# A change to a kernel

A Trainium2 kernel in Tile. Each change is traced through the code before it is run; then its result is given, and at the end why.

## The inputs

From the reference program:

~~~python
D_MODEL = 1024
BATCH = 1
SEQ = 512
DEPTH = 2
A_WIDTH = D_MODEL // 2
A_GROUPS = 4
A_GROUP_DIM = A_WIDTH // A_GROUPS
CHUNK = 128
B_WIDTH = D_MODEL // 2
B_HEAD_DIM = 64
B_HEADS = B_WIDTH // B_HEAD_DIM
DILATED_PATTERNS = ((128, 1), (512, 4), (2048, 16))
Q_BLOCK = 128
ROPE_THETA = 10000.0
AB_IN = 2 * A_WIDTH + 3 * B_WIDTH
CONV_WIDTH = 31
FFN_DIM = 2816
FFN_CONV_WIDTH = 3
EPS = 1e-6
NEG = -1e30
N_EVEN = (DEPTH + 1) // 2
N_ODD = DEPTH // 2
kernel_name = "hybrid_gmlp_dilated_conformer_convffn"
_drawn_inputs = setup_inputs
def setup_inputs(seed: int = 0) -> dict:
    key = jax.random.key(seed)
    ks = jax.random.split(key, 32)
    D, F = D_MODEL, FFN_DIM
    def nrm(k, shape, scale):
        return jax.random.normal(k, shape, jnp.float32) * scale
    start = jax.random.randint(ks[2], (BATCH, 1), 0, 1024, dtype=jnp.int32)
    positions = (start + jnp.arange(SEQ, dtype=jnp.int32)[None, :]).astype(jnp.int32)
    return {
        "x": nrm(ks[0], (BATCH, SEQ, D), 1.0),
        "c": nrm(ks[1], (BATCH, D), 1.0),
        "positions": positions,
        "ada_w": nrm(ks[3], (DEPTH, D, 6 * D), 0.5 * D ** -0.5),
        "ada_b": nrm(ks[4], (DEPTH, 6 * D), 0.01),
        "norm_mix_g": 1.0 + nrm(ks[5], (DEPTH, D), 0.02),
        "norm_ffn_g": 1.0 + nrm(ks[6], (DEPTH, D), 0.02),
        "ab_w_in": nrm(ks[7], (N_EVEN, D, AB_IN), D ** -0.5),
        "a_vnorm_g": 1.0 + nrm(ks[8], (N_EVEN, A_GROUPS, A_GROUP_DIM), 0.02),
        "a_spatial_w": nrm(ks[9], (N_EVEN, A_GROUPS, CHUNK, CHUNK), CHUNK ** -0.5),
        "a_spatial_b": 1.0 + nrm(ks[10], (N_EVEN, A_GROUPS, CHUNK), 0.1),
        "b_q_norm_g": 1.0 + nrm(ks[11], (N_EVEN, B_HEAD_DIM), 0.02),
        "b_k_norm_g": 1.0 + nrm(ks[12], (N_EVEN, B_HEAD_DIM), 0.02),
        "ab_w_out": nrm(ks[13], (N_EVEN, A_WIDTH + B_WIDTH, D), (A_WIDTH + B_WIDTH) ** -0.5),
        "conv_pw1_w": nrm(ks[14], (N_ODD, D, 2 * D), D ** -0.5),
        "conv_pw1_b": nrm(ks[15], (N_ODD, 2 * D), 0.01),
        "conv_dw_w": nrm(ks[16], (N_ODD, CONV_WIDTH, D), CONV_WIDTH ** -0.5),
        "conv_dw_b": nrm(ks[17], (N_ODD, D), 0.01),
        "conv_ln_g": 1.0 + nrm(ks[18], (N_ODD, D), 0.02),
        "conv_ln_b": nrm(ks[19], (N_ODD, D), 0.01),
        "conv_pw2_w": nrm(ks[20], (N_ODD, D, D), D ** -0.5),
        "conv_pw2_b": nrm(ks[21], (N_ODD, D), 0.01),
        "ffn_up_w": nrm(ks[22], (DEPTH, D, 2 * F), D ** -0.5),
        "ffn_dw_w": nrm(ks[23], (DEPTH, FFN_CONV_WIDTH, 2 * F), FFN_CONV_WIDTH ** -0.5),
        "ffn_dw_b": nrm(ks[24], (DEPTH, 2 * F), 0.01),
        "ffn_down_w": nrm(ks[25], (DEPTH, F, D), F ** -0.5),
    }
def setup_inputs(seed=0):
    import zlib
    import numpy as np
    out = dict(_drawn_inputs(seed))
    spreads = {}
    factors = {'ada_b': 3.629,
     'norm_mix_g': 8.0,
     'norm_ffn_g': 6.445,
     'a_vnorm_g': 8.0,
     'a_spatial_b': 3.448,
     'b_q_norm_g': 8.0,
     'b_k_norm_g': 8.0,
     'conv_pw1_b': 64.0,
     'conv_dw_b': 64.0,
     'conv_ln_g': 64.0,
     'conv_ln_b': 64.0,
     'conv_pw2_b': 64.0,
     'ffn_dw_b': 24.868}
    for name, (base, spread) in spreads.items():
        noise = np.random.default_rng([zlib.crc32(name.encode()), seed]).standard_normal(out[name].shape)
        drawn = base * np.exp(spread * noise) if base else spread * noise
        out[name] = __import__('jax').numpy.asarray(drawn.astype(out[name].dtype))
    for name, factor in factors.items():
        out[name] = (out[name] * factor).astype(out[name].dtype)
    return out
~~~

## The kernel

This version passes the check below. Parts that the changes do not touch are left out, as marked.

~~~python
from contextlib import ExitStack
import numpy as np
import concourse.bass as bass
import concourse.tile as tile
from concourse import mybir
from concourse.masks import make_identity
from concourse._compat import with_exitstack
F32 = mybir.dt.float32
F32R = mybir.dt.float32r
I32 = mybir.dt.int32
AF = mybir.ActivationFunctionType
ALU = mybir.AluOpType
AX = mybir.AxisListType
PSUM = bass.MemoryType.PSUM
P = 128
D = 1024
KT = 8
S = 512
TT = 4
F = 2816
FT = 22
EPS = 1e-6
# ... lines 23 to 28 stand in the diff
        m, e = np.frexp(v)
        q = float(np.ldexp(np.round(np.ldexp(m, bits)), int(e) - bits))
        out.append(q)
        v = v - q
    return out
@with_exitstack
def body(ctx, tc, x, c, positions, ada_w, ada_b, norm_mix_g, norm_ffn_g, ab_w_in, a_vnorm_g,
         a_spatial_w, a_spatial_b, b_q_norm_g, b_k_norm_g, ab_w_out, conv_pw1_w, conv_pw1_b,
         conv_dw_w, conv_dw_b, conv_ln_g, conv_ln_b, conv_pw2_w, conv_pw2_b, ffn_up_w, ffn_dw_w,
         ffn_dw_b, ffn_down_w, mtab, invf, out):
    nc = tc.nc
    V, A, PE = nc.vector, nc.scalar, nc.tensor
    cp = ctx.enter_context(tc.tile_pool(name="cp", bufs=1))
    wp = ctx.enter_context(tc.tile_pool(name="wp", bufs=3))
# ... lines 43 to 49 stand in the diff
        return f"{s}_{cnt[0]}"
    def slot(dt=F32, shape=None, name="t"):
        return tp.tile(shape or [P, S], dt, tag="t", name=nm(name))
    def small(n, name="s", dt=F32):
        return sp.tile([P, n], dt, tag=f"s{n}", name=nm(name))
    def psum(shape=None, name="ps"):
        return pp.tile(shape or [P, S], F32, tag="ps", name=nm(name))
    dp = ctx.enter_context(tc.tile_pool(name="dp", bufs=1, space=bass.MemoryType.DRAM))
    ydr = [dp.tile([P + 1, YW], F32, name=f"yd{i}") for i in range(2)]
    ident = cp.tile([P, P], F32, name="ident")
    make_identity(nc, ident)
    ones = cp.tile([P, P], F32, name="ones")
    V.memset(ones, 1.0)
    def as_rows(ap):
        nd = len(ap.shape)
        if nd == 1:
            return ap.rearrange("(k p) -> k p", p=P)
        if nd == 2:
            return ap.rearrange("a (k p) -> (a k) p", p=P)
        return ap.rearrange("a b (k p) -> (a b k) p", p=P)
    groups = [
# ... lines 71 to 80 left out
    colt = {}
    staged = []
    def load_rows(g):
        tot = 0
        n = len(staged)
        st = slot(shape=[P, 4, P], name="st") if n % 4 == 0 else staged[-1][3]
        spans = []
        for name, ap in g:
            r = as_rows(ap)
            m = r.shape[0]
            nc.sync.dma_start(st[tot:tot + m, n % 4, :], r)
            spans.append((name, tot, m))
            tot += m
        staged.append((st[:tot, n % 4, :], spans, tot, st))
    def cols(i):
        st, spans, tot, _ = staged[i]
        ps = psum([P, P], "cps")
        PE.transpose(ps[:, :tot], st, ident[:tot, :tot])
        t = cp.tile([P, tot], F32, name=nm("cols"))
        V.tensor_copy(t, ps[:, :tot])
        for name, o, n in spans:
            colt[name] = t[:, o:o + n]
    def rsqrt_cols(dst, v, n):
        hi = small(n, "ri", I32)
        V.tensor_scalar(hi, v.bitcast(I32), 1, None, op0=ALU.logical_shift_right)
# ... lines 106 to 110 left out
        for it in range(3):
# ... lines 112 to 115 left out
            yn = dst if it == 2 else small(n, "rn")
            V.scalar_tensor_tensor(yn, w, 1.5, y, op0=ALU.add, op1=ALU.mult)
            y = yn
    def bcast(cols, n):
        dg = slot(shape=[P, n, P], name="dg")
        V.tensor_tensor(dg, ident[:, None, :].to_broadcast([P, n, P]),
                        cols[:, :, None].to_broadcast([P, n, P]), op=ALU.mult)
        ps = psum([P, n * P], "bc")
        PE.matmul(ps, ones, dg.rearrange("p a b -> p (a b)"), start=True, stop=True)
        return ps
    def hsl(ap, h):
        return ap if h is None else ap[:, h * 256:(h + 1) * 256]
    def split(src):
        hi = slot(F32R, name="hi")
        lo = slot(F32R, name="lo")
        A.activation(hi, src, AF.Copy)
        V.tensor_tensor(lo, src, hi.bitcast(F32), op=ALU.subtract)
        return hi, lo
    def mm3(ps, l, r, start, stop):
        PE.matmul(ps, l[0], r[0], start=start, stop=False)
# ... lines 136 to 142 stand in the diff
        r = []
        for i in range(FT // 2):
            r += [(ffn_up_w[l], 0, KT, (i * 256,), 256), (ffn_up_w[l], 0, KT, (F + i * 256,), 256)]
        for c in range(4):
            r += [(ffn_down_w[l], k0, nk, (c * 256,), 256) for k0, nk in ((0, 8), (8, 8), (16, 6))]
        return r
    stream += ffn_stream(0)
    stream += [(conv_pw1_w[0], 0, KT, (D + c * P, c * P), P) for c in range(KT)]
    stream += [(conv_pw2_w[0], 0, KT, (c * 256,), 256) for c in range(4)]
    stream += ffn_stream(1)
    raws, parts = [], []
    def pull_raw():
        w2d, k0, nk, cs, w = stream[len(raws)]
        raw = wp.tile([P, KT, 256], F32, tag="raw", name=nm("raw"))
        wv = w2d.rearrange("(k p) n -> p k n", p=P)
        for i, c0 in enumerate(cs):
            nc.sync.dma_start(raw[:, :nk, i * w:(i + 1) * w], wv[:, k0:k0 + nk, c0:c0 + w])
        raws.append((raw, nk))
    def pull_split():
        raw, nk = raws[len(parts)]
        res = []
        for a in range(0, nk, 4):
            n = min(4, nk - a)
            hi = wp.tile([P, 4, 256], F32R, tag="whi", bufs=4, name=nm("whi"))
            lo = wp.tile([P, 4, 256], F32R, tag="wlo", bufs=4, name=nm("wlo"))
            A.activation(hi[:, :n, :], raw[:, a:a + n, :], AF.Copy)
            V.tensor_tensor(lo[:, :n, :], raw[:, a:a + n, :], hi.bitcast(F32)[:, :n, :], op=ALU.subtract)
            res += [(hi[:, i, :], lo[:, i, :]) for i in range(n)]
        parts.append(res)
# ... lines 172 to 180 left out
    def gemm_fm(ws, acts, m, ps, first=True, last=True, h=None, ks=None):
        ks = range(len(ws)) if ks is None else ks
        for k in ks:
            w = tuple(t[:, m * P:(m + 1) * P] for t in ws[k])
            mm3(hsl(ps, h), w, tuple(hsl(t, h) for t in acts[k]), first and k == ks[0], last and k == ks[-1])
    def gemm_tm2(ws, acts, u, ps, ks, first, last):
        for t in range(2):
            tt = 2 * u + t
            for k in ks:
                a = tuple(q[:, tt * P:(tt + 1) * P] for q in acts[k])
                mm3(ps[:, t, :], a, ws[k], first and k == ks[0], last and k == ks[-1])
    def behind_dve():
        ins = next(i for i in reversed(nc.cur_bb.bb.instructions) if i.engine == mybir.EngineType.DVE)
        return tc.issue_after(ins)
    due = []
    now = [0]
    def later(n, f):
        cnt[0] += 1
        due.append((now[0] + n, cnt[0], f))
    def tick():
        now[0] += 1
        while True:
            ready = sorted(d for d in due if d[0] <= now[0])
            if not ready:
                break
# ... lines 206 to 239 stand in the diff
            for v in range(2):
                for e in range(2):
                    r = 2 * v + e
                    PE.matmul(ps[32 * r:32 * r + 32, :], cst[:, k + e, :], ra[v][k // 2][:, e, :],
                              start=(k == 0), stop=(k == KT - 2), tile_position=(0, 32 * r))
        row = slot(shape=[P, 256], name="adar")
        A.activation(row, ps, AF.Copy)
        return row
    def blk_cols(b, row):
        tps = psum([P, 2, P], "adT")
        for q in range(2):
            PE.transpose(tps[:, q, :], row[:, q * P:(q + 1) * P], ident)
        s4 = small(4, "ads")
        V.tensor_reduce(s4.rearrange("p (v q) -> p v q", v=2),
                        tps.rearrange("p q (v e z) -> p v q e z", v=2, e=2)[:, :, :, :, 0], axis=AX.X, op=ALU.add)
# ... lines 255 to 296 stand in the diff
        if k % 2:
# ... lines 298 to 303 stand in the diff
    var0 = small(TT, "var")
# ... lines 305 to 409 stand in the diff
        def cols():
            tps = psum([P, 2, P], "adT")
            for b in range(2):
                PE.transpose(tps[:, b, :], row[:, b * P:(b + 1) * P], ident)
            o = 48 * l + 8 * v
            V.tensor_tensor(mod[l][v].rearrange("p (r b) -> p r b", b=2),
                            tps.rearrange("p b (r z) -> p r b z", z=32)[:, :, :, 0],
                            colt["adab"][:, o:o + 8].rearrange("p (r b) -> p r b", b=2), op=ALU.add)
        later(1, cols)
    def ada_dve(l, v):
        acc = None
# ... lines 421 to 427 stand in the diff
                else:
                    V.scalar_tensor_tensor(acc, raw, cact[:, k:k + 1], acc, op0=ALU.mult, op1=ALU.add)
            if k < KT - 1:
                yield
        def red():
            ps = psum([P, 256], "adps")
            for r in range(4):
                PE.matmul(ps[32 * r:32 * r + 32, :], ones[:, 0:32], acc[:, r * 256:(r + 1) * 256],
                          start=True, stop=True, tile_position=(0, 32 * r))
            ada_finish(l, v, ps)
        later(2, red)
        yield
    def ada_rest():
        for l, v in [(0, v) for v in range(2, 6)] + [(1, v) for v in range(6)]:
            yield from ada_dve(l, v)
    ada_it = ada_rest()
    def ada_step(n=1):
        for _ in range(n):
            next(ada_it, None)
    qkT, rq, vt, ybs, van, yas = {}, {}, {}, {}, {}, {}
    def qk_post(name, ch, pss):
# ... lines 449 to 464 left out
        cc, sw = rot[name]
        rots = []
        for u in range(2):
# ... lines 468 to 472 left out
            for t in range(2):
                tt = 2 * u + t
# ... lines 475 to 482 left out
            rots.append(o)
        def tr():
            for pr in range(2):
                ps = psum(name="qkps")
                for tt in range(TT):
                    o = (tt % 2) * 256 + pr * P
                    PE.transpose(ps[:, tt * P:(tt + 1) * P], rots[tt // 2][:, o:o + P], ident)
                t = slot(name=f"{name}T")
                A.activation(t, ps, AF.Copy)
                qkT[name, ch * 2 + pr] = t
        return tr
    def v_post(ch, pss):
        for u in range(2):
            vt[ch, u] = slot(shape=[P, 2, 256], name="v")
            A.activation(vt[ch, u], pss[u], AF.Copy)
    ypair = {}
    def head(hd):
        pr, b = hd // 2, (hd % 2) * 64
        ch, off = pr // 2, (hd % 4) * 64
        den = small(TT, "den")
# ... lines 503 to 508 stand in the diff
            s3 = psum(name="s3")
            for i, s in ((0, s02[:, 0:P]), (1, s1), (2, s02[:, P:S]), (3, s3)):
                n = (i + 1) * P
                PE.matmul(s, qT[b:b + 64, i * P:(i + 1) * P], kT[b:b + 64, :n], start=True, stop=True)
            for i, s in ((0, s02[:, 0:P]), (1, s1), (2, s02[:, P:S]), (3, s3)):
                n = (i + 1) * P
                p = slot(shape=[P, n], name="p")
                V.tensor_tensor_reduce(p, s, mt[:, 384 - i * P:], scale=-1.0, scalar=3e38, op0=ALU.add,
                                       op1=ALU.min, accum_out=nmx[:, i:i + 1])
                A.activation(p, p, AF.Exp, bias=nmx[:, i:i + 1], scale=-1.0, accum_out=den[:, i:i + 1])
                pt[i] = p
            rd = small(TT, "rden")
# ... lines 521 to 524 left out
        def trans():
            t0 = psum(name="pT0")
            t13 = psum(name="pT13")
            t2 = psum([P, 256], "pT2")
            dst = {0: t0, 1: t13[:, 0:384], 2: t2, 3: t13[:, 384:S]}
# ... lines 530 to 533 left out
            A.activation(s0, t0, AF.Copy)
            s13 = slot(name="pt13")
            A.activation(s13, t13, AF.Copy)
            s2 = slot(shape=[P, 256], name="pt2")
            A.activation(s2, t2, AF.Copy)
            pts.update({0: s0, 1: s13[:, 0:384], 2: s2, 3: s13[:, 384:S]})
        def pv():
            if hd % 2 == 0:
                ypair[pr] = pts
                return
            y = psum(name="y")
            for j in range(TT):
                for e, p in ((0, ypair[pr]), (1, pts)):
                    o = off - 64 + 64 * e
                    PE.matmul(y[64 * e:64 * e + 64, j * P:], vt[ch, j // 2][:, j % 2, o:o + 64], p[j],
                              start=(j == 0), stop=(j == TT - 1))
            ybs[pr] = split(y)
        return scores, trans, pv
    def heads(hs, t0):
# ... lines 553 to 560 stand in the diff
    later(3, trq)
    later(4, trk)
    heads(range(0, 4), 5)
    wps = {}
    def wst_():
        ps = psum([P, 4, P], "wps")
        for g in range(4):
            PE.transpose(ps[:, g, :], wsr[:, g, :], ident)
        t = slot(shape=[P, 4, P], name="wst")
        V.tensor_copy(t, ps)
# ... lines 571 to 579 stand in the diff
            gemm_tm2(ws, h0, u, ps, range(KT), True, True)
            pss.append(ps)
            if u == 1:
# ... lines 583 to 594 stand in the diff
                vg = slot(shape=[P, 2, 256], name="van")
                A.activation(vg, pss[u], AF.Gelu)
                st = small(24, "bst")
                mv = small(8, "bmv")
                for q in range(4):
                    V.bn_stats(st[:, q * 6:(q + 1) * 6], vg[:, q // 2, (q % 2) * P:(q % 2 + 1) * P])
                    V.bn_aggr(mv[:, 2 * q:2 * q + 2], st[:, q * 6:(q + 1) * 6])
                ve = small(4, "bve")
                V.tensor_scalar_add(ve, mv.rearrange("p (g a) -> p g a", a=2)[:, :, 1], EPS)
                r = small(4, "brs")
                rsqrt_cols(r, ve, 4)
                for q in range(4):
                    sl = vg[:, q // 2, (q % 2) * P:(q % 2 + 1) * P]
# ... lines 608 to 618 stand in the diff
            for tt in range(TT):
                PE.matmul(fps[:, tt, :], van[tt, ch][:, m * P:(m + 1) * P], wps[0][:, g, :], start=True, stop=True)
# ... lines 621 to 633 stand in the diff
            self.t = slot(name="ssum")
            self.new = {0: True, 1: True}
            self.h = [(slot(F32R, name="hhi"), slot(F32R, name="hlo")) for _ in range(KT)] if False else [None] * KT
            self.amod = None
        def add(self, k, h=None):
            new = self.new[h or 0]
            for q in ((0, 1) if h is None else (h,)):
                self.new[q] = False
            if new:
                A.activation(hsl(self.t, h), hsl(xs[k], h), AF.Square)
            else:
                sq = slot(shape=[P, S if h is None else 256], name="sq")
                A.activation(sq, hsl(xs[k], h), AF.Square)
                V.tensor_tensor(hsl(self.t, h), hsl(self.t, h), sq, op=ALU.add)
        def rows(self, h):
            ps = psum([P, 2], "vps")
            for i in range(2):
                tt = 2 * h + i
                PE.matmul(ps[:, i:i + 1], self.t[:, tt * P:(tt + 1) * P], ones[:, 0:1], start=True, stop=True)
            v = small(2, "var")
            V.tensor_scalar(v, ps, 1.0 / D, EPS, op0=ALU.mult, op1=ALU.add)
            self.r = small(2, "rstd")
            rsqrt_cols(self.r, v, 2)
        def make(self, h):
            rps = bcast(self.r, 2)
            if self.amod is None:
                self.amod = small(KT, "amod")
                V.scalar_tensor_tensor(self.amod, mod[self.l][self.v_sc], 1.0, self.g, op0=ALU.add, op1=ALU.mult)
            for k in range(KT):
                self.h[k] = h_tile(self.l, k, self.amod, self.sh, rps, h, self.h[k])
    def resid(ps, l, v, k, h=None):
        V.scalar_tensor_tensor(hsl(xs[k], h), hsl(ps, h), mod[l][v][:, k:k + 1], hsl(xs[k], h), op0=ALU.mult,
                               op1=ALU.add)
    def proj_out(acts, l, nrm, order):
# ... lines 668 to 674 stand in the diff
                gemm_fm(ws, acts, m, ps, ks=order)
                resid(ps, l, 2, k)
                nrm.add(k)
                tick()
        w2 = [next_w(), next_w()]
        pss = [psum() for _ in range(4)]
        for h in range(2):
            for q in range(4):
                gemm_fm(w2[q // 2], acts, q % 2, pss[q], h=h, ks=order)
                resid(pss[q], l, 2, 4 + q, h)
                nrm.add(4 + q, h)
                if h == 1 and q == 1:
                    nrm.rows(0)
                if h == 1 and q == 3:
                    nrm.make(0)
                if q % 2:
                    tick()
    nrm = Norm(0, 3, 4, "nfg")
    ys = [yas[g] for g in range(4)] + [ybs[p] for p in range(4)]
# ... lines 694 to 699 left out
    def start_halves(nrm, nch):
        ws = [next_w() for _ in range(nch)]
        pss = [psum() for _ in range(2 * nch)]
# ... lines 703 to 713 left out
    def conv_ffn(l, nrm, nxt):
        def conv3(ps, m):
            acc = slot(name="acc")
            A.activation(acc, ps, AF.Identity, bias=colt["fdb"][:, 44 * l + m:44 * l + m + 1],
                         scale=fdw(l, 2, m))
# ... lines 719 to 722 left out
        pss = start_halves(nrm, 2)
        for i in range(FT // 2):
            sa = []
            for half in range(2):
                ws = next_w() if i else None
# ... lines 728 to 744 left out
        for ch in range(4):
            pss = [psum(), psum()] if ch < 3 or nxt is None else None
            ks3 = ((0, 8), (8, 8), (16, 6))
            if ch < 3 or nxt is None:
                for k0, nk in ks3:
                    ws = next_w()
# ... lines 751 to 758 left out
            else:
                ws = next_w()
                pss = [[psum([P, 256]) for m in range(2)] for h in range(2)]
# ... lines 762 to 831 left out
    def conf_post(k, pg, pa):
        sg = slot(name="sg")
        A.activation(sg, pg, AF.Sigmoid, bias=colt["pw1b"][:, 8 + k:9 + k])
# ... lines 835 to 840 left out
        src = yd[1:P + 1]
# ... lines 842 to 854 left out
        A.activation(xs[k], xs[k], AF.Identity, bias=gb2[:, k:k + 1])
# ... lines 856 to 874 left out
    pss = start_halves(nrm1, 2)
    for k in range(KT):
        if k < 2:
            pg, pa = pss[2 * k:2 * k + 2]
        else:
            ws = next_w()
# ... lines 881 to 888 left out
    for tt in range(TT):
# ... lines 890 to 900 left out
        V.tensor_tensor(z, z, mups, op=ALU.subtract)
        V.tensor_tensor(z, z, rps, op=ALU.mult)
        A.activation(z, z, AF.Silu, scale=colt["lng"][:, k:k + 1], bias=colt["lnb"][:, k:k + 1])
# ... lines 904 to 919 left out
def kernel(**inputs):
# ... lines 921 to 924 left out
    mtab, invf = _consts()
    named = [(n, np.ascontiguousarray(inputs[n])) for n in _INS] + [("mtab", mtab), ("invf", invf)]
    for name, a in named:
        arrays[f"in_{name}_dram"] = a
        args.append(nc.dram_tensor(f"in_{name}_dram", a.shape, mybir.dt.from_np(a.dtype),
                                   kind="ExternalInput").ap())
    args.append(nc.dram_tensor("out_0_dram", (1, S, D), F32, kind="ExternalOutput").ap())
# ... lines 932 to 935 left out
~~~

## The check

Each version is built for the chip and then run in the instruction-level simulator with its race detector on. The run must end, and the outputs must be finite and agree with the reference within bounds. A version can fail by a data race, a semaphore race, a deadlock, NaN or inf, wrong values, a read of memory that it has not written, or a refusal by the build. The simulator fills memory that was never written with NaN and refuses most reads of bytes that still belong to an earlier tile. Tile gives a tile its slot at its first write; tiles of one tag take their slots in the order in which the code first writes them, while other ready work may be reordered; a deadlock over slots is found when the kernel is built.

## Change 1, to the kernel above

~~~diff
--- before.py
+++ after.py
@@ -23,6 +23,8 @@
 INV_2PI = 0.15915494309189535
 NQ = (4, 4, 4, 4, 4, 4, 4, 4)
 YW = 516
+ADA_LATE = 0
+HEAD_EARLY = 300
 def _pieces(v, n, bits=12):
     out = []
     for _ in range(n):
@@ -43,7 +45,7 @@
     tp = ctx.enter_context(tc.tile_pool(name="tp", bufs=55))
     sp = ctx.enter_context(tc.tile_pool(name="sp", bufs=4))
     pp = ctx.enter_context(tc.tile_pool(name="pp", bufs=8, space=PSUM))
-    ctx.enter_context(tc.manual_schedule(engines={mybir.EngineType.PE}))
+    ctx.enter_context(tc.manual_schedule(engines={mybir.EngineType.PE, mybir.EngineType.DVE}))
     cnt = [0]
     def nm(s):
         cnt[0] += 1
@@ -136,7 +138,7 @@
         PE.matmul(ps, l[0], r[1], start=False, stop=False)
         PE.matmul(ps, l[1], r[0], start=False, stop=stop)
     stream = []
-    for c0 in (1280, 1792, 2304, 512, 768, 0, 256):
+    for c0 in (0, 1280, 1792, 2304, 512, 768, 256):
         stream.append((ab_w_in[0], 0, KT, (c0,), 256))
     stream += [(ab_w_out[0], 0, KT, (c * 256,), 256) for c in range(4)]
     def ffn_stream(l):
@@ -206,34 +208,44 @@
             d = ready[0]
             due.remove(d)
             d[2]()
-    load_rows(groups[0])
-    cols(0)
-    cact = cp.tile([P, KT], F32, name="cact")
-    A.activation(cact, colt["c"], AF.Silu)
-    cst = cp.tile([P, KT, 32], F32, name="cst")
-    V.memset(cst, 0.0)
-    V.tensor_copy(cst[:, :, 0], cact)
-    xin = [[slot(name="xin") for _ in range(2)] for _ in range(TT)]
-    for tt in range(TT):
-        for h in range(2):
-            nc.sync.dma_start(xin[tt][h], x[0, tt * P:(tt + 1) * P, h * S:(h + 1) * S])
+    def h_tile(l, k, amod, sh, rows, h=None, into=None):
+        n = S if h is None else 256
+        t = slot(shape=[P, n], name="ht")
+        V.scalar_tensor_tensor(t, hsl(xs[k], h), amod[:, k:k + 1], rows, op0=ALU.mult, op1=ALU.mult)
+        hi, lo = into or (slot(F32R, name="hhi"), slot(F32R, name="hlo"))
+        A.activation(hsl(hi, h), t, AF.Identity, bias=sh[:, k:k + 1])
+        V.scalar_tensor_tensor(hsl(lo, h), t, sh[:, k:k + 1], hsl(hi.bitcast(F32), h), op0=ALU.add,
+                               op1=ALU.subtract)
+        return hi, lo
+    E = mybir.EngineType
+    in_order = tc.manual_schedule(engines={E.DVE, E.Activation, E.SP})
+    in_order.__enter__()
     adav = [ada_w[l].rearrange("(k p) n -> p k n", p=P) for l in range(2)]
     mod = [[cp.tile([P, KT], F32, name=f"mod{l}_{v}") for v in range(6)] for l in range(2)]
     winv = ab_w_in[0].rearrange("(k p) n -> p k n", p=P)
-    def blk_load(b):
-        ra = []
-        for v in (1, 0):
-            ts_ = [slot(shape=[P, 2, 256], name="adaw") for _ in range(4)]
-            for i, t in enumerate(ts_):
-                nc.sync.dma_start(t, adav[0][:, 2 * i:2 * i + 2, v * D + b * 256:v * D + (b + 1) * 256])
-            ra.append(ts_)
-        rw = []
+    wraw = [wp.tile([P, KT, 256], F32, tag="raw", name=nm("raw")) for _ in range(3)]
+    raws0 = len(wraw)
+    def blk_load(b, between=()):
+        between = list(between)
+        ra = ([], [])
+        n = 0
+        def load(dst, src):
+            nonlocal n
+            nc.sync.dma_start(dst, src)
+            n += 1
+            if n % 2 == 0 and between:
+                between.pop(0)()
+        for i in range(4):
+            for j, v in enumerate((1, 0)):
+                t = slot(shape=[P, 2, 256], name="adaw")
+                load(t, adav[0][:, 2 * i:2 * i + 2, v * D + b * 256:v * D + (b + 1) * 256])
+                ra[j].append(t)
         for ch in range(3):
-            t = slot(shape=[P, 2, 256], name="braw")
             c0 = 1024 + ch * 512
-            nc.sync.dma_start(t, winv[:, 2 * b:2 * b + 2, c0:c0 + 256])
-            rw.append(t)
-        return ra, rw
+            load(wraw[ch][:, 2 * b:2 * b + 2, :], winv[:, 2 * b:2 * b + 2, c0:c0 + 256])
+        for f in between:
+            f()
+        return ra
     def blk_ada(b, ra):
         ps = psum([P, 256], "adps")
         for k in range(0, KT, 2):
@@ -255,42 +267,39 @@
         for i, v in enumerate((1, 0)):
             V.tensor_tensor(mod[0][v][:, 2 * b:2 * b + 2], s4[:, 2 * i:2 * i + 2],
                             colt["adab"][:, 8 * v + 2 * b:8 * v + 2 * b + 2], op=ALU.add)
-    def blk_w(rw):
-        res = []
-        for t in rw:
-            hi = wp.tile([P, 2, 256], F32R, tag="whi", bufs=4, name=nm("whi"))
-            lo = wp.tile([P, 2, 256], F32R, tag="wlo", bufs=4, name=nm("wlo"))
-            A.activation(hi, t, AF.Copy)
-            V.tensor_tensor(lo, t, hi.bitcast(F32), op=ALU.subtract)
-            res.append((hi, lo))
-        return res
-    blk = [blk_load(0)]
+    xin = [[slot(name="xin") for _ in range(2)] for _ in range(TT)]
+    rows0 = list(groups[0])
+    xl = [(tt, h) for h in range(2) for tt in range(TT)]
+    st0 = slot(shape=[P, 4, P], name="st")
+    tot, spans0 = 0, []
+    for i, (tt, h) in enumerate(xl):
+        nc.sync.dma_start(xin[tt][h], x[0, tt * P:(tt + 1) * P, h * S:(h + 1) * S])
+        if i % 2 and rows0:
+            name, ap = rows0.pop(0)
+            r = as_rows(ap)
+            nc.sync.dma_start(st0[tot:tot + r.shape[0], 0, :], r)
+            spans0.append((name, tot, r.shape[0]))
+            tot += r.shape[0]
+    staged.append((st0[:tot, 0, :], spans0, tot, st0))
     posr = sp.tile([TT, P], I32, tag="posr", bufs=1, name="posr")
-    nc.sync.dma_start(posr, positions.rearrange("b (t p) -> (b t) p", p=P))
     fr = sp.tile([P, 32], F32, tag="invf", bufs=1, name="fr")
-    nc.sync.dma_start(fr, bass.AP(tensor=invf.tensor, offset=invf.offset, ap=[[0, P], [1, 32]]))
-    gbs = {}
+    gbs = {name: sp.tile([P, 64], F32, tag=f"gb{name}", bufs=1, name=f"gb{name}") for name in ("q", "k")}
+    smalls = [lambda: nc.sync.dma_start(posr, positions.rearrange("b (t p) -> (b t) p", p=P)),
+              lambda: nc.sync.dma_start(fr, bass.AP(tensor=invf.tensor, offset=invf.offset, ap=[[0, P], [1, 32]]))]
     for name, g in (("q", b_q_norm_g), ("k", b_k_norm_g)):
-        gbs[name] = sp.tile([P, 64], F32, tag=f"gb{name}", bufs=1, name=f"gb{name}")
-        nc.sync.dma_start(gbs[name], bass.AP(tensor=g.tensor, offset=g.offset, ap=[[0, P], [1, 64]]))
-    mt = slot(name="mtab")
-    nc.sync.dma_start(mt, mtab)
-    for g in groups[1:]:
-        load_rows(g)
-    wsr = slot(shape=[P, 4, P], name="wsr")
-    nc.sync.dma_start(wsr, a_spatial_w[0].rearrange("g t s -> t g s"))
-    nc.gpsimd.affine_select(out=wsr, in_=wsr, pattern=[[0, 4], [-1, P]], compare_op=ALU.is_ge,
-                            fill=0.0, base=0, channel_multiplier=1)
-    sbb = slot(shape=[P, 4, P], name="sbb")
-    sb = a_spatial_b
-    nc.sync.dma_start(sbb.rearrange("p a b -> p (a b)"),
-                        bass.AP(tensor=sb.tensor, offset=sb.offset, ap=[[0, P], [1, 4 * P]]))
+        smalls.append(lambda name=name, g=g: nc.sync.dma_start(
+            gbs[name], bass.AP(tensor=g.tensor, offset=g.offset, ap=[[0, P], [1, 64]])))
+    blk = [blk_load(0, smalls), blk_load(1)]
     ss0 = small(TT * 2, "ss0")
-    for tt in range(TT):
-        for h in range(2):
-            A.activation(slot(name="junk"), xin[tt][h], AF.Square, accum_out=ss0[:, tt * 2 + h:tt * 2 + h + 1])
     xs = [cp.tile([P, S], F32, name=f"x{k}") for k in range(KT)]
-    for k in range(KT):
+    def square(tt, h):
+        dst = ss0[:, tt * 2 + h:tt * 2 + h + 1]
+        if tt % 2:
+            V.tensor_tensor_reduce(slot(name="junk"), xin[tt][h], xin[tt][h], scale=1.0, scalar=0.0, op0=ALU.mult,
+                                   op1=ALU.add, accum_out=dst)
+        else:
+            A.activation(slot(name="junk"), xin[tt][h], AF.Square, accum_out=dst)
+    def x_fm(k):
         ps = psum()
         for tt in range(TT):
             PE.transpose(ps[:, tt * P:(tt + 1) * P], xin[tt][k // 4][:, (k % 4) * P:(k % 4 + 1) * P], ident)
@@ -298,6 +307,19 @@
             V.tensor_copy(xs[k], ps)
         else:
             A.activation(xs[k], ps, AF.Copy)
+    cact = cp.tile([P, KT], F32, name="cact")
+    cst = cp.tile([P, KT, 32], F32, name="cst")
+    V.memset(cst, 0.0)
+    A.activation(cact, ones[:, :KT], AF.Silu)
+    for tt in range(TT):
+        square(tt, 0)
+    for k in range(4):
+        x_fm(k)
+    for tt in range(TT):
+        square(tt, 1)
+    cols(0)
+    A.activation(cact, colt["c"], AF.Silu)
+    V.tensor_copy(cst[:, :, 0], cact)
     ssv = ss0.rearrange("p (t h) -> p t h", h=2)
     v0 = small(TT, "v0")
     V.tensor_tensor(v0, ssv[:, :, 0], ssv[:, :, 1], op=ALU.add)
@@ -305,105 +327,164 @@
     V.tensor_scalar(var0, v0, 1.0 / D, EPS, op0=ALU.mult, op1=ALU.add)
     r0 = small(TT, "rstd")
     rsqrt_cols(r0, var0, TT)
+    for k in range(4, KT):
+        x_fm(k)
+    row = blk_ada(0, blk[0])
     r0ps = bcast(r0, TT)
-    r0s = slot(name="r0")
-    A.activation(r0s, r0ps, AF.Copy)
-    row = blk_ada(0, blk[0][0])
-    posf = sp.tile([TT, P], F32, tag="posf", bufs=1, name="posf")
-    V.tensor_copy(posf, posr)
-    pps = psum([P, TT], "pos")
-    PE.transpose(pps, posf, ident[:TT, :TT])
-    posc = small(TT, "posc")
-    V.tensor_copy(posc, pps)
-    blk_cols(0, row)
-    NA = TT * 32
-    def rt(name, dt=F32):
-        return slot(dt, [P, NA], name)
-    ang = rt("ang")
-    V.tensor_tensor(ang.rearrange("p (t e) -> p t e", t=TT), fr[:, None, :].to_broadcast([P, TT, 32]),
-                    posc[:, :, None].to_broadcast([P, TT, 32]), op=ALU.mult)
-    ahi_r = rt("ahi", F32R)
-    V.tensor_copy(ahi_r, ang)
-    ahi = ahi_r.bitcast(F32)
-    alo = rt("alo")
-    V.tensor_tensor(alo, ang, ahi, op=ALU.subtract)
-    turns = rt("turns")
-    V.memset(turns, 0.0)
-    pc = _pieces(INV_2PI, 5, 11)
-    def frac_add(t, v):
-        iv = rt("iv", I32)
-        V.tensor_copy(iv, v)
-        fv = rt("fv")
-        V.tensor_tensor(fv, v, iv, op=ALU.subtract)
-        if t is None:
-            return fv
-        V.tensor_tensor(t, t, fv, op=ALU.add)
-        return t
-    for a, p in [(ahi, p) for p in pc] + [(alo, p) for p in pc[:4]]:
-        v = rt("v")
-        V.tensor_scalar_mul(v, a, p)
-        frac_add(turns, v)
-    sn = frac_add(None, turns)
-    cturn = rt("cturn")
-    V.tensor_scalar_add(cturn, sn, 0.25)
-    cn = frac_add(None, cturn)
-    sc_t = slot(shape=[P, 2, TT, 32], name="sincos")
-    sint, cost = sc_t[:, 0], sc_t[:, 1]
-    for dst, src in ((sint, sn), (cost, cn)):
-        V.tensor_scalar(src, src, 0.5, -0.5, op0=ALU.min, op1=ALU.max)
-        A.activation(dst.rearrange("p t e -> p (t e)"), src, AF.Sin, scale=float(2 * np.pi))
     rot = {}
-    for name in ("q", "k"):
-        gb = gbs[name]
-        gneg = sp.tile([P, 32], F32, tag=f"gn{name}", bufs=1, name=f"gn{name}")
-        V.tensor_scalar_mul(gneg, gb[:, 32:64], -1.0)
-        rtab = slot(shape=[P, 2, TT, 64], name=f"rot{name}")
-        cc, sw = rtab[:, 0], rtab[:, 1]
-        for h in range(2):
-            gh = gb[:, None, h * 32:(h + 1) * 32].to_broadcast([P, TT, 32])
-            V.tensor_tensor(cc[:, :, h * 32:(h + 1) * 32], cost, gh, op=ALU.mult)
-        V.tensor_tensor(sw[:, :, 0:32], sint, gneg[:, None, :].to_broadcast([P, TT, 32]), op=ALU.mult)
-        V.tensor_tensor(sw[:, :, 32:64], sint, gb[:, None, 0:32].to_broadcast([P, TT, 32]), op=ALU.mult)
-        rot[name] = (cc, sw)
-    def h_tile(l, k, amod, sh, rows, h=None, into=None):
-        n = S if h is None else 256
-        t = slot(shape=[P, n], name="ht")
-        V.scalar_tensor_tensor(t, hsl(xs[k], h), amod[:, k:k + 1], rows, op0=ALU.mult, op1=ALU.mult)
-        hi, lo = into or (slot(F32R, name="hhi"), slot(F32R, name="hlo"))
-        A.activation(hsl(hi, h), t, AF.Identity, bias=sh[:, k:k + 1])
-        V.scalar_tensor_tensor(hsl(lo, h), t, sh[:, k:k + 1], hsl(hi.bitcast(F32), h), op0=ALU.add,
-                               op1=ALU.subtract)
-        return hi, lo
+    def rotary():
+        NA = TT * 32
+        def rt(name, dt=F32):
+            return slot(dt, [P, NA], name)
+        ang = rt("ang")
+        V.tensor_tensor(ang.rearrange("p (t e) -> p t e", t=TT), fr[:, None, :].to_broadcast([P, TT, 32]),
+                        posc[:, :, None].to_broadcast([P, TT, 32]), op=ALU.mult)
+        ahi_r = rt("ahi", F32R)
+        V.tensor_copy(ahi_r, ang)
+        ahi = ahi_r.bitcast(F32)
+        alo = rt("alo")
+        V.tensor_tensor(alo, ang, ahi, op=ALU.subtract)
+        turns = rt("turns")
+        V.memset(turns, 0.0)
+        pc = _pieces(INV_2PI, 5, 11)
+        yield
+        def frac_add(t, v):
+            iv = rt("iv", I32)
+            V.tensor_copy(iv, v)
+            fv = rt("fv")
+            V.tensor_tensor(fv, v, iv, op=ALU.subtract)
+            if t is None:
+                return fv
+            V.tensor_tensor(t, t, fv, op=ALU.add)
+            return t
+        for a, p in [(ahi, p) for p in pc] + [(alo, p) for p in pc[:4]]:
+            v = rt("v")
+            V.tensor_scalar_mul(v, a, p)
+            frac_add(turns, v)
+            yield
+        sn = frac_add(None, turns)
+        cturn = rt("cturn")
+        V.tensor_scalar_add(cturn, sn, 0.25)
+        cn = frac_add(None, cturn)
+        yield
+        sc_t = slot(shape=[P, 2, TT, 32], name="sincos")
+        sint, cost = sc_t[:, 0], sc_t[:, 1]
+        for dst, src in ((sint, sn), (cost, cn)):
+            V.tensor_scalar(src, src, 0.5, -0.5, op0=ALU.min, op1=ALU.max)
+            A.activation(dst.rearrange("p t e -> p (t e)"), src, AF.Sin, scale=float(2 * np.pi))
+        yield
+        for name in ("q", "k"):
+            gb = gbs[name]
+            gneg = sp.tile([P, 32], F32, tag=f"gn{name}", bufs=1, name=f"gn{name}")
+            V.tensor_scalar_mul(gneg, gb[:, 32:64], -1.0)
+            rtab = slot(shape=[P, 2, TT, 64], name=f"rot{name}")
+            cc, sw = rtab[:, 0], rtab[:, 1]
+            for h in range(2):
+                gh = gb[:, None, h * 32:(h + 1) * 32].to_broadcast([P, TT, 32])
+                V.tensor_tensor(cc[:, :, h * 32:(h + 1) * 32], cost, gh, op=ALU.mult)
+            V.tensor_tensor(sw[:, :, 0:32], sint, gneg[:, None, :].to_broadcast([P, TT, 32]), op=ALU.mult)
+            V.tensor_tensor(sw[:, :, 32:64], sint, gb[:, None, 0:32].to_broadcast([P, TT, 32]), op=ALU.mult)
+            rot[name] = (cc, sw)
+            yield
+    rot_it = rotary()
+    mt = slot(name="mtab")
+    wsr = slot(shape=[P, 4, P], name="wsr")
+    sbb = slot(shape=[P, 4, P], name="sbb")
     h0 = []
     pss0 = [None] * 6
+    def blk_gemm(wb, b, e, us):
+        k = 2 * b + e
+        for j in us:
+            ch, u = divmod(j, 2)
+            if pss0[j] is None:
+                pss0[j] = psum([P, 2, 256], "g0")
+            for t in range(2):
+                tt = 2 * u + t
+                hl = tuple(q[:, tt * P:(tt + 1) * P] for q in h0[k])
+                mm3(pss0[j][:, t, :], hl, (wb[ch][0][:, e, :], wb[ch][1][:, e, :]),
+                    k == 0 and t == 0, k == KT - 1 and t == 1)
+    def blk_hi(b):
+        wb = []
+        for ch in range(3):
+            hi = slot(F32R, [P, 2, 256], "bwhi")
+            lo = slot(F32R, [P, 2, 256], "bwlo")
+            A.activation(hi, wraw[ch][:, 2 * b:2 * b + 2, :], AF.Copy)
+            wb.append((hi, lo))
+        return wb
+    def blk_lo(b, wb, ch):
+        V.tensor_tensor(wb[ch][1], wraw[ch][:, 2 * b:2 * b + 2, :], wb[ch][0].bitcast(F32), op=ALU.subtract)
+    xr = {}
+    def scaled(k):
+        xr[k] = slot(name="xr")
+        V.tensor_tensor(xr[k], xs[k], r0ps, op=ALU.mult)
+    def blk_h(b):
+        k = 2 * b
+        a0 = small(2, "amod")
+        V.scalar_tensor_tensor(a0, mod[0][1][:, k:k + 2], 1.0, colt["nmg"][:, k:k + 2], op0=ALU.add, op1=ALU.mult)
+        for e in range(2):
+            hi, lo = slot(F32R, name="hhi"), slot(F32R, name="hlo")
+            A.activation(hi, xr[k + e], AF.Identity, scale=a0[:, e:e + 1], bias=mod[0][0][:, k + e:k + e + 1])
+            h0.append((hi, lo))
+        return a0
+    def blk_hlo(b, a0, e):
+        k = 2 * b + e
+        t = slot(name="ht")
+        V.tensor_scalar(t, xr[k], a0[:, e:e + 1], mod[0][0][:, k:k + 1], op0=ALU.mult, op1=ALU.add)
+        V.tensor_tensor(h0[k][1], t, h0[k][0].bitcast(F32), op=ALU.subtract)
+    posf = sp.tile([TT, P], F32, tag="posf", bufs=1, name="posf")
+    posc = small(TT, "posc")
+    V.tensor_copy(posf, posr)
+    wb = blk_hi(0)
+    blk_lo(0, wb, 0)
+    scaled(0)
+    blk_cols(0, row)
+    scaled(1)
+    a0 = blk_h(0)
+    blk_lo(0, wb, 1)
     for b in range(4):
+        blk_hlo(b, a0, 0)
+        if b == 0:
+            blk_lo(0, wb, 2)
+        blk_hlo(b, a0, 1)
+        if b < 2:
+            blk.append(blk_load(b + 2))
+        if b == 1:
+            nc.sync.dma_start(mt, mtab)
+            for g in groups[1:]:
+                load_rows(g)
+            nc.sync.dma_start(wsr, a_spatial_w[0].rearrange("g t s -> t g s"))
+            sb = a_spatial_b
+            nc.sync.dma_start(sbb.rearrange("p a b -> p (a b)"),
+                              bass.AP(tensor=sb.tensor, offset=sb.offset, ap=[[0, P], [1, 4 * P]]))
+        blk_gemm(wb, b, 0, range(6))
+        if b == 0:
+            pps = psum([P, TT], "pos")
+            PE.transpose(pps, posf, ident[:TT, :TT])
+            V.tensor_copy(posc, pps)
         if b < 3:
-            blk.append(blk_load(b + 1))
-        else:
-            while len(raws) < 3:
-                pull_raw()
-        a0 = small(KT, "amod")
-        V.scalar_tensor_tensor(a0[:, 2 * b:2 * b + 2], mod[0][1][:, 2 * b:2 * b + 2], 1.0,
-                               colt["nmg"][:, 2 * b:2 * b + 2], op0=ALU.add, op1=ALU.mult)
-        for k in (2 * b, 2 * b + 1):
-            h0.append(h_tile(0, k, a0, mod[0][0], r0s))
-        wb = blk_w(blk[b][1])
+            scaled(2 * b + 2)
+            scaled(2 * b + 3)
+            wbn = blk_hi(b + 1)
+            for ch in range(3):
+                blk_lo(b + 1, wbn, ch)
+            for _ in range((2, 4, 4)[b]):
+                next(rot_it, None)
+            row = blk_ada(b + 1, blk[b + 1])
+        blk_gemm(wb, b, 1, range(2))
         if b < 3:
-            row = blk_ada(b + 1, blk[b + 1][0])
-        for e in range(2):
-            k = 2 * b + e
-            for ch in range(3):
-                for u in range(2):
-                    if pss0[2 * ch + u] is None:
-                        pss0[2 * ch + u] = psum([P, 2, 256], "g0")
-                    ps = pss0[2 * ch + u]
-                    for t in range(2):
-                        tt = 2 * u + t
-                        hl = tuple(q[:, tt * P:(tt + 1) * P] for q in h0[k])
-                        mm3(ps[:, t, :], hl, (wb[ch][0][:, e, :], wb[ch][1][:, e, :]),
-                            k == 0 and t == 0, k == KT - 1 and t == 1)
-            if e == 0 and b < 3:
-                blk_cols(b + 1, row)
+            blk_cols(b + 1, row)
+            a0 = blk_h(b + 1)
+        blk_gemm(wb, b, 1, range(2, 6))
+        if b < 3:
+            wb = wbn
+    for _ in rot_it:
+        pass
+    while len(raws) < 2:
+        pull_raw()
+    pull_split()
+    in_order.__exit__(None, None, None)
+    nc.gpsimd.affine_select(out=wsr, in_=wsr, pattern=[[0, 4], [-1, P]], compare_op=ALU.is_ge,
+                            fill=0.0, base=0, channel_multiplier=1)
     def ada_finish(l, v, ps):
         row = slot(shape=[P, 256], name="adar")
         A.activation(row, ps, AF.Copy)
@@ -421,7 +502,7 @@
         for k in range(KT):
             raw = wp.tile([P, D], F32, tag="araw", bufs=2, name=nm("araw"))
             nc.sync.dma_start(raw, ada_w[l, k * P:(k + 1) * P, v * D:(v + 1) * D])
-            with behind_dve():
+            with behind_dve(), tc.high_priority(offset=-ADA_LATE):
                 if acc is None:
                     acc = wp.tile([P, D], F32, tag="aacc", bufs=1, name=nm("aacc"))
                     V.tensor_scalar_mul(acc, raw, cact[:, 0:1])
@@ -503,6 +584,9 @@
         nmx = small(TT, "nmx")
         pt = {}
         def scores():
+            with tc.high_priority(offset=HEAD_EARLY):
+                scores_()
+        def scores_():
             qT, kT = qkT["q", pr], qkT["k", pr]
             s02 = psum(name="s02")
             s1 = psum([P, 256], "s1")
@@ -553,8 +637,9 @@
         for i, hd in enumerate(hs):
             s, t, p = head(hd)
             later(t0 + i, s)
-            later(t0 + i + 1, t)
-            later(t0 + i + 2, p)
+            g = 1 if hd == 7 else 2
+            later(t0 + i + g, t)
+            later(t0 + i + g + 1, p)
     trq = qk_post("q", 0, pss0[0:2])
     trk = qk_post("k", 0, pss0[2:4])
     v_post(0, pss0[4:6])
@@ -571,9 +656,9 @@
         wps[0] = t
         cols(1)
     later(4, wst_)
-    def in_chunk(post):
+    def in_chunk(post, steps):
         ws = next_w()
-        ada_step(3)
+        ada_step(steps)
         pss = []
         for u in range(2):
             ps = psum([P, 2, 256], "gi")
@@ -583,12 +668,9 @@
                 post(pss)
             tick()
     def q1(pss):
-        later(3, qk_post("q", 1, pss))
+        later(5, qk_post("q", 1, pss))
     def k1(pss):
-        later(3, qk_post("k", 1, pss))
-    in_chunk(q1)
-    in_chunk(k1)
-    in_chunk(lambda pss: (v_post(1, pss), heads(range(4, 8), 4)))
+        later(4, qk_post("k", 1, pss))
     def va_post(ch):
         def f(pss):
             for u in range(2):
@@ -608,11 +690,17 @@
                     V.tensor_scalar(sl, sl, mv[:, 2 * q:2 * q + 1], r[:, q:q + 1], op0=ALU.subtract, op1=ALU.mult)
                 van[2 * u, ch], van[2 * u + 1, ch] = vg[:, 0], vg[:, 1]
         return f
-    in_chunk(va_post(0))
-    in_chunk(va_post(1))
-    for ch in range(2):
+    us, fs = {}, {}
+    def ua_chunk(ch, steps):
         ws = next_w()
-        ada_step(3)
+        ada_step(steps)
+        for m in range(2):
+            ps = psum()
+            gemm_fm(ws, h0, m, ps)
+            us[2 * ch + m] = slot(name="ua")
+            A.activation(us[2 * ch + m], ps, AF.Gelu)
+            tick()
+    def gate(ch):
         for m in range(2):
             g = 2 * ch + m
             fps = psum([P, TT, P], "f")
@@ -621,13 +709,22 @@
             t = slot(name="fy")
             V.scalar_tensor_tensor(t.rearrange("p (c t) -> p c t", c=TT), fps, colt["vng"][:, g:g + 1],
                                    sbb[:, g, None, :].to_broadcast([P, TT, P]), op0=ALU.mult, op1=ALU.add)
-            ps = psum()
-            gemm_fm(ws, h0, m, ps)
-            u = slot(name="ua")
-            A.activation(u, ps, AF.Gelu)
-            V.tensor_tensor(t, t, u, op=ALU.mult)
-            yas[g] = split(t)
-            tick()
+            fs[g] = t
+    def gated(ch):
+        for m in range(2):
+            g = 2 * ch + m
+            V.tensor_tensor(fs[g], fs[g], us[g], op=ALU.mult)
+            yas[g] = split(fs[g])
+    ua_chunk(0, 0)
+    in_chunk(q1, 0)
+    in_chunk(k1, 0)
+    in_chunk(lambda pss: (v_post(1, pss), heads(range(4, 8), 2)), 3)
+    in_chunk(va_post(0), 3)
+    later(2, lambda: (gate(0), gated(0)))
+    in_chunk(va_post(1), 3)
+    later(1, lambda: gate(1))
+    ua_chunk(1, 5)
+    gated(1)
     class Norm:
         def __init__(self, l, v_sh, v_sc, gname):
             self.l, self.sh, self.v_sc, self.g = l, mod[l][v_sh], v_sc, colt[gname][:, 8 * l:8 * l + 8]
@@ -668,7 +765,7 @@
         for ch in range(2):
             ws = next_w()
             if l == 0:
-                ada_step(2 - ch)
+                ada_step(5)
             for m in range(2):
                 k = 2 * ch + m
                 ps = psum()
~~~

### Trace

1. Hunks in order.
- Constants `ADA_LATE = 0`, `HEAD_EARLY = 300`.
- The body-wide `manual_schedule` now holds PE and DVE.
- `mm3` and its operands are unchanged. `stream` moves c0=0 to the front.
- The opening is rewritten under a second `manual_schedule` of DVE, Activation and SP. It touches, among others, tags `t` (55), `raw` (3), `ps` (8 banks), `s2`, `s4`, `s8`.
- `blk_load` writes `wraw` instead of `braw` slots. Squares are split over ACT and DVE.
- `x_fm`, `scaled`, `blk_h`, `blk_hlo`, `blk_hi`, `blk_lo`, `blk_gemm` and the generator `rotary` replace inline code.
- `ada_dve` and `scores` gain priorities.
- `heads` delays trans by 2 (1 for head 7). Chunk order and `ada_step` counts change. `ua`/gate/gated are split.

2. Stream order. `stream` gives 0, 1280, 1792, 2304, 512, 768, 256. The calls are `ua_chunk(0)`, q1, k1, v1, va0, va1, `ua_chunk(1)`. They match one for one. The body of `next_w` is left out.

3. Are all rows of `groups[0]` loaded? `if i % 2 and rows0` pops at i=1,3,5,7, so up to four entries. c (8 rows), adab (96) and nmg (16) already make 120 of 128 rows, so few entries can fit. The list itself is left out.

4. Operand checks. `V.tensor_tensor_reduce(... scale=1.0, scalar=0.0, op0=mult, op1=add)` yields the sum of squares into `ss0`. `scaled` has one PSUM input (`r0ps`) and one in SBUF, and the Trainium skill's PSUM page allows one PSUM tensor input on VectorE. `blk_hlo` uses two fp32 `[P,1]` scalars of one dtype. `t = xr*a0 + sh` is what ACT computes for hi, so lo is the residue.

5. Who writes before the first read in the block loop?
- b=0: `blk_lo` ran for ch 0, 1 and 2; `blk_hlo` fills both lo tiles; `posc` is written before the first `next(rot_it)`.
- b=1: `blk_hi(2)` reads columns 4 and 5 of `wraw`, loaded by `blk_load(2)` at b=0.
- b=2: `blk_hi(3)` reads what `blk_load(3)` wrote at b=1.
- b=3: nothing new is loaded, and `for _ in rot_it` fills `rot` before `qk_post`.

6. PSUM in the block loop. `r0ps` is held until `scaled(7)`, plus six `g0` banks, makes 7. The eighth serves pos, then adps, then adT, each freed by an earlier-coded DVE or ACT read. That fits. `start` stays `k == 0 and t == 0`, the first matmul of each bank, so the t=1 half finds cleared bits.

7. Slots of tag `t` in the block loop, in code order. After `blk_load(1)`: 8 xin + st0 + 16 adaw = 25. At b=1 after `blk_hi(2)` and the three tables: about 45, plus two or three rotary temporaries, below 55. No blockage there.

8. Ticks. `ua_chunk(0)` takes ticks 1, 2; q1 3, 4; k1 5, 6; v1 7, 8; va0 9, 10; va1 11, 12; ua1 13, 14. q1 posts at now=3, due 8. k1 posts at now=5, due 9. `heads(range(4, 8), 2)` posts at now=7, so scores of head 4 is due at 9 with a larger count than k1's transposes. `qkT` therefore exists. Heads 6 and 7 finish at 14. `gate(0)` is due at 12 and `gate(1)` at 13, before `gated(1)`. Values are consistent.

9. Modulation. Steps total 0+0+3+3+3+5 = 14, then 5+5 = 24, giving v=2, 3 and 4. v=4 ends at now=16, its `red` is due at 18 and its columns at 19. `nrm.make(0)` comes before tick 22. The data arrives in time.

10. The accumulator: does the in-order DVE accept `aacc` with `bufs=1`? `ada_dve` makes eight yields per vector. The eighth step ends with `later(2, red)`. va1 calls `ada_step(3)` at now=10, which is steps 7, 8 and 9. Step 8 registers `red` of v=2, due at tick 12. Step 9 at once traces `V.tensor_scalar_mul(acc, raw, cact[:, 0:1])` into a new `aacc` tile. The only slot is still owned by the old acc, whose last reader is `PE.matmul(... acc[:, r * 256:...])` in `red`, coded two ticks later. Before the change DVE was free, so that multiply could be held back while other DVE work passed it. Now `engines={PE, DVE}` keeps every later-coded DVE instruction behind it. `high_priority(offset=-ADA_LATE)` with 0 moves nothing in a fixed order.

11. Can PE reach `red` with DVE stopped there? PE is in order too. Code between them:
- va1 u=0 gemm: 1 bank.
- Tick 11: p3 writes `y` (1 bank). `split(y)` needs a DVE read, which is stuck, and its lo tile is first written by DVE. Then t4, then s6, which takes `s02`, `s1`, `s3` (3 banks), freed only by DVE `tensor_tensor_reduce`.
- va1 u=1 gemm: 1 bank.
- Tick 12, by count: p4, t5, s7 (3 banks, DVE-freed), `gate(0)` with two `fps` banks (DVE-freed), then `red`. The gate was registered before va1's `ada_step`, so it precedes `red`.

12. Count with every ACT copy assumed free to run: y 1 + s6 3 + s7 3 + fps 1 = 8 banks. The second `fps` of `gate(0)` needs a ninth, which only a stuck DVE read releases. The slot order makes it stricter. The lo of `split(y)` is an unwritten `t` tile, so t4's copies, which first write later `t` tiles, wait as well. Their three banks, y, s6's three and va1's u=0 bank make 8, and the u=1 gemm already lacks one.

13. The cycle is: DVE multiply waits for the `aacc` slot; the slot waits for `red` on PE; PE waits for a bank; the bank waits for a DVE read behind the multiply. No left-out line lies inside these ticks except `next_w`, which is coded before step 9, and the softmax scaling in scores, which only adds DVE work.

14. Weighing. Stream order, operands, flags, ticks and space close. The body-wide DVE order against the one-slot accumulator does not, and it holds on every schedule, since both engines are fixed. The scheduler should run out of moves over slots while the kernel is built, before any value is computed. The forecast is a deadlock.

Verdict before the run: it deadlocks (chance of passing: 6 in 100).

### Result

The version deadlocked.

~~~text
DeadlockException: Deadlock detected!
Tile whi_602_2465 (needed by I-2467, InstActivation from kernel.py::170) is waiting for a slot of tag 'whi' of pool 'wp' (bufs=4); all of that tag's slots are held by whi_437_1815, whi_439_1819, whi_515_2131, whi_517_2135.
Tile gi_542_2255 (needed by I-2256, InstMatmult from kernel.py::137) is waiting for a slot of tag 'ps' of pool 'pp' (bufs=8); all of that tag's slots are held by gi_524_2149, pT0_528_2211, pT13_529_2212, pT2_530_2213, s02_534_2230, s1_535_2231, s3_536_2232, y_525_2198.
Tile araw_607_2476 (needed by I-2477, InstDMACopy from kernel.py::504) is waiting for a slot of tag 'araw' of pool 'wp' (bufs=2); all of that tag's slots are held by araw_522_2145, araw_606_2473.
Tile raw_665_2732 (needed by I-2733, InstDMACopy from kernel.py::161) is waiting for a slot of tag 'raw' of pool 'wp' (bufs=3); all of that tag's slots are held by raw_514_2129, raw_601_2463, raw_647_2643.
Tile aacc_523_2147 (needed by I-2148, InstTensorScalarPtr from kernel.py::508) is waiting for a slot of tag 'aacc' of pool 'wp' (bufs=1); all of that tag's slots are held by aacc_377_1593.
If the tiles on a line above must be live at the same time, raise bufs= for their tag or give some of them another tag.
  line 1029, in kernel: with tile.TileContext(nc) as tc:
~~~

## Trying a fix

Step 10 of the trace names it: aacc_523 waits on aacc_377, and gi_542 on eight `ps` banks. The body-wide `mybir.EngineType.DVE` is the fault. Freeing DVE there, unlike a second `aacc` slot, also covers `w2` in `proj_out`, where a third weight split is likely coded ahead.

~~~diff
--- before.py
+++ after.py
@@ -46,5 +46,5 @@
     sp = ctx.enter_context(tc.tile_pool(name="sp", bufs=4))
     pp = ctx.enter_context(tc.tile_pool(name="pp", bufs=8, space=PSUM))
-    ctx.enter_context(tc.manual_schedule(engines={mybir.EngineType.PE, mybir.EngineType.DVE}))
+    ctx.enter_context(tc.manual_schedule(engines={mybir.EngineType.PE}))
     cnt = [0]
     def nm(s):
~~~

The waiting `aacc` multiply no longer holds back the DVE reads that free `y`, `s02`, `s1` and `s3`, so PE reaches `red`. The opening keeps its own DVE order through `in_order`. No tile or byte is added. The remaining risk is the stretch the first run never reached: delayed heads, `gate` and `gated` together bring tag `t` to roughly 50 of 55 slots by recount, and left-out lines may add to that. Chance of passing: 77 in 100.

The patched version passed the check.

The run confirms that freeing DVE in the body-wide call clears the deadlock; the patched version was not run on a chip. The bank count stands in steps 11 and 12, not step 10. The `w2` remark guesses at left-out lines and no run tested it, nor the "roughly 50" slots; a pass shows only that 55 suffice. The patch cures the fault and gives up the fixed DVE order after `in_order` ends.

## Why change 1 failed

An in-order engine may not be given a write that needs the slot of an earlier tile whose last read is coded later, if reaching that read needs something that only instructions of the same engine coded after the write free. Here the last reader is `red`, deferred by `later(2, red)`. Before the change only PE was fixed in the body, so DVE reads coded after the multiply could pass it and free the banks that PE needed.

On a chip. The build stops while the instructions are being ordered, so no program exists and nothing reaches a chip.

The trace in hindsight. Steps 10 to 12 decided it, and step 12's second count gives exactly the eight banks of the message. Step 13 is false in "No left-out line lies inside these ticks except `next_w`" and the softmax scaling: `trans`, coded for head 4 at tick 11, also has left-out lines between its `dst` and the `A.activation` copies, and so has `rsqrt_cols`, which va1's post calls before tick 12. The conclusion stands, since the message shows the three banks of `trans` held. Recounted and right: due ticks 8, 9 and 12, totals 14 and 24 (step 9 prints one zero too few for the seven calls, which leaves the sum as it is), and `red` at 18. Step 3 rested on a left-out group list and step 7's "about 45" is an estimate. The patched version keeps those printed lines and `bufs=55`, so its simulator pass settles the row fit and the slots; it does not confirm the 45.

To carry over. When an engine is added to `manual_schedule`, find each write on it that needs the slot of an earlier tile whose last read is coded after that write. Count the PSUM banks that the other in-order engine needs before reaching that read.
